# A change to a kernel

A Trainium2 kernel in raw Bass. Each change is traced through the code before it is run; then its result is given, and at the end why.

## The inputs

From the reference program:

~~~python
D_MODEL = 1024
BATCH = 1
SEQ = 512
DEPTH = 1
DEC_BATCH = 1
DEC_SEQ = 64
PAST_LEN = 512
CHUNK = 64
N_META = 16
QBLOCK = 128
EPS = 1e-6
D_SSM = 2 * D_MODEL
SSM_HEAD_DIM = 64
SSM_HEADS = D_SSM // SSM_HEAD_DIM
SSM_GROUPS = 8
SSM_HPG = SSM_HEADS // SSM_GROUPS
D_STATE = 128
CONV_W = 4
D_CONV = D_SSM + 2 * SSM_GROUPS * D_STATE
ATTN_HEADS = 16
ATTN_HEAD_DIM = 64
D_ATTN = ATTN_HEADS * ATTN_HEAD_DIM
D_FF = 2816
OFF_XBC = D_SSM
OFF_DT = OFF_XBC + D_CONV
OFF_Q = OFF_DT + SSM_HEADS
OFF_K = OFF_Q + D_ATTN
OFF_V = OFF_K + D_ATTN
OFF_F = OFF_V + D_ATTN
OFF_GS = OFF_F + ATTN_HEADS
OFF_GA = OFF_GS + D_MODEL
D_IN_PROJ = OFF_GA + D_MODEL
kernel_name = 'fox_ssd_gated_hybrid_stream'
~~~

The reference program's inputs, by name, type and shape:

~~~text
x_prompt: float32 [1, 512, 1024]
x_sample: float32 [1, 64, 1024]
cache_k: float32 [1, 1, 512, 16, 64]
cache_v: float32 [1, 1, 512, 16, 64]
cache_logf: float32 [1, 1, 512, 16]
state_ssm: float32 [1, 1, 32, 64, 128]
state_conv: float32 [1, 1, 3, 4096]
meta_tokens: float32 [16, 1024]
norm_ffn1: float32 [1, 1024]
ffn1_w_in: float32 [1, 1024, 5632]
ffn1_w_out: float32 [1, 2816, 1024]
norm_mix: float32 [1, 1024]
w_in: float32 [1, 1024, 11312]
conv_w: float32 [1, 4, 4096]
conv_b: float32 [1, 4096]
dt_bias: float32 [1, 32]
a_log: float32 [1, 32]
d_skip: float32 [1, 32]
f_bias: float32 [1, 16]
ssm_norm: float32 [1, 2048]
w_br_ssm: float32 [1, 2048, 1024]
w_br_attn: float32 [1, 1024, 1024]
w_out: float32 [1, 1024, 1024]
norm_ffn2: float32 [1, 1024]
ffn2_w_in: float32 [1, 1024, 5632]
ffn2_w_out: float32 [1, 2816, 1024]
norm_final: float32 [1024]
~~~

## The kernel

This version passes the check below. Parts that the changes do not touch are left out, as marked.

~~~python
from contextlib import ExitStack, contextmanager
import concourse.bass as bass
from concourse import mybir
F32 = mybir.dt.float32
F32R = mybir.dt.float32r
BF16 = mybir.dt.bfloat16
ALU = mybir.AluOpType
ACT = mybir.ActivationFunctionType
AX = mybir.AxisListType
P = 128
D = 1024
SAMPLE = 64
# ... lines 13 to 17 left out
KT = D // P
# ... lines 19 to 29 left out
OFF_K = OFF_Q + D
OFF_V = OFF_K + D
OFF_F = OFF_V + D
OFF_GS = OFF_F + HEADS
OFF_GA = OFF_GS + D
# ... lines 35 to 38 left out
TILES = 5
ROWS = [128, 128, 128, 128, TOK - 512]
HALF = TOK // 2
BANK = 512
PC_CONVW, PC_CONVB, PC_NORM, PC_SSMN, PC_STATE, PC_END = 0, 128, 160, 192, 208, 304
NORM_FFN1, NORM_MIX, NORM_FFN2, NORM_FINAL = range(4)
CS_ = 3
CP_ = CS_ + SAMPLE + 3
# ... lines 47 to 53 stand in the diff
DENSE = TOK - META
DENSE_ROWS = [128, 128, 128, 128, DENSE - 512]
class Count:
    def __init__(self, start=0):
        self.n, self.i, self.per = start, None, 0
    def __call__(self, more=0):
# ... lines 60 to 75 left out
class Duo:
    def __init__(self, ffn, q, into, part, n, fast, d, i, c):
# ... lines 78 to 80 left out
        self.last_into = into and n == PARTS[part][1] - 1
        self.nt = KT if into else PARTS[part][1]
        first = (PLAIN_IN[ffn] - 1 - q) % 2 == 0
        self.at = (2048 if first else 0) if into else (2560 if n % 2 else 0)
def duos_of(ffn):
    d, i, c, out = (FF_TILES - PLAIN_IN[0]) * ffn, FF_TILES * ffn, 0, []
    for part, (_, nt) in enumerate(PARTS):
# ... lines 88 to 95 left out
ADDED = 8 * len(PARTS)
# ... lines 97 to 155 left out
    before = {6: [("rows", 1, 0)] * (g == 0)}
# ... lines 157 to 173 left out
    for at, piece in enumerate(pieces(duos)):
# ... lines 175 to 188 left out
    at = [step[1:3] for step in order].index((0, 2))
# ... lines 190 to 192 left out
    for at, piece in enumerate(pieces(range(DUOS, DUOS + GATE_DUOS))):
# ... lines 194 to 242 left out
    before = PAST if t == 0 else t * P - SAMPLE
# ... lines 244 to 246 left out
def fox_ssd_hybrid_kernel(nc, x_prompt, x_sample, cache_k, cache_v, cache_logf, state_ssm, state_conv,
# ... lines 248 to 253 left out
    with ctx:
# ... lines 255 to 258 left out
        def both(name, shape, scope=ctx):
# ... lines 260 to 268 left out
        raw = sb("raw", [P, 2, KT, 256])
        wh = sb("wh", [P, 2, KT, 256], F32R)
        wl = sb("wl", [P, 2, KT, 256], F32R)
# ... lines 272 to 278 left out
        par = sb("par", [P, PC_END])
# ... lines 280 to 283 left out
        epsb = sb("epsb", [P, 1])
        rcol = sb("rcol", [P, 16])
# ... lines 286 to 308 left out
            F1["full"] = sb("full1", [P, 2, TOK], F32, s)
# ... lines 310 to 316 left out
        with ExitStack() as s:
            sb("xin_behind_hh", [P, (KT + 6) * TOK], F32, s)
            xin = sb("xin", [P, TILES, D], F32, s)
# ... lines 320 to 391 left out
            G2["full"] = sb("full2", [P, 2, DENSE], F32, s)
# ... lines 393 to 422 left out
        x_in = [sem("x_in0"), sem("x_in1")]
        dsk_in = sem("dsk_in")
        par_in, consts, par_T, par_ready = sem("par_in"), sem("consts"), sem("par_T"), sem("par_ready")
# ... lines 426 to 428 left out
        lin_out, act_free, dve_free = sem("lin_out"), sem("act_free"), sem("dve_free")
# ... lines 430 to 461 left out
        gk_ready, xt_first, xt_made = sem("gk_ready"), sem("xt_first"), sem("xt_made")
        xt_hi, xt_ready = sem("xt_hi"), sem("xt_ready")
        first_in, first_hi, first_split, space_part = sem("first_in"), sem("first_hi"), sem("first_split"), sem("space_part")
# ... lines 465 to 509 left out
        def first_half(w, j):
            return space(w, FFN_DUOS[0][0]).rearrange("p (k c) -> p k c", c=256)[:, :, j * P:(j + 1) * P]
# ... lines 512 to 519 left out
        def _(sp):
            st = Stream()
            def load(slot, parts):
                sp.wait_ge(split_done, st.duo(PRIMED - 1))
                for dst, src in parts:
                    sp.dma_start(dst, src).then_inc(raw_ready[slot], 16)
# ... lines 526 to 535 left out
            def ffn(e, win, wout, slots):
                for duo in FFN_DUOS[e]:
                    t0, nt = PARTS[duo.part]
                    s = slots[duo.q % 2]
                    if duo.into:
                        c = (t0 + duo.n) * P
                        if e == 0 and duo.q == 0:
                            sp.dma_start(r(s, 0, KT, 0, P), win[:, :, c:c + P]).then_inc(first_in, 16)
                            load(s, [(r(s, 0, 4, P, 256), win[:, 0:4, c + FF:c + FF + P]), (r(s, 4, KT, P, 256), win[:, 4:KT, c + FF:c + FF + P])])
                            continue
                        if e == 0 and duo.q == 1:
                            sp.dma_start(dsk[:, :], d_skip[0:1, :].to_broadcast([P, SSM_HEADS])).then_inc(dsk_in, 16)
                            sp.wait_ge(x_in[1], 16 * 5)
# ... lines 549 to 553 left out
            for dst, src in (
# ... lines 555 to 562 left out
                sp.dma_start(dst, src).then_inc(par_in, 16)
# ... lines 564 to 595 left out
            def store_rows(to_sample, to_prompt, c, src, s):
                to_s = to_sample[0, 0].rearrange("t h d -> t (h d)")[:, bass.ds(c, 256)]
                to_p = to_prompt[0, 0].rearrange("t h d -> t (h d)")[:, bass.ds(c, 256)]
                sp.dma_start(to_s, src[0:64, 0, :]).then_inc(s, 16)
                sp.dma_start(to_p[0:64], src[64:128, 0, :]).then_inc(s, 16)
                sp.dma_start(to_p[64:448].rearrange("(t p) c -> p t c", p=P), src[:, 1:4, :]).then_inc(s, 16)
                sp.dma_start(to_p[448:528], src[0:80, 4, :]).then_inc(s, 16)
            def mid(now, steps):
                for step in flat(steps):
# ... lines 605 to 633 left out
                    elif kind == "cst":
                        sp.wait_ge(cst_ready, i * 2 + (PRIMED + g + 1))
                        for k, dst in enumerate((conv_sample[0, 0], conv_prompt[0, 0])):
                            for c0, n, off in ((0, 256, i * 512 + 256 * g), (256, P, i * 256 + (D_SSM + P * g)),
                                               (384, P, i * 256 + (D_SSM + D + P * g))):
                                sp.dma_start(dst[:, bass.ds(off, n)], cst[:, k, c0:c0 + n]).then_inc(cst_out, 16)
                    elif kind == "s4":
# ... lines 641 to 644 left out
                        for k, dst in enumerate((ssm_sample, ssm_prompt)):
                            sp.dma_start(state_rows(dst, i * 2 + g), sto[:, 2 * k:2 * k + 2, :]).then_inc(sto_out, 16)
# ... lines 647 to 655 left out
                    elif kind == "cache":
                        sp.wait_ge(act_free, i * MID_OUTS + (KT + 1 + OUT_AT[7]))
# ... lines 658 to 683 left out
            for f in range(2, KT + 1, 2):
                c = slice((f - 2) * P, f * P)
# ... lines 686 to 694 left out
        def _(pool):
# ... lines 696 to 698 left out
                pool.wait_ge(gch, chain.up())
            def settle():
                pool.sem_inc(passed, 1)
            pool.sem_inc(z_used, PRIMED)
            def input_first(e, G, k):
                half, m, which = G["half"], 2 * k, (NORM_FFN1, NORM_FFN2)[e]
# ... lines 705 to 714 stand in the diff
                duos = FFN_DUOS[e]
                pool.wait_ge(*((ss_ready, 2) if e else (xt_made, 4)))
                if e == 0:
                    pool.wait_ge(sq_in, TILES)
                for duo in duos:
                    if not duo.fast:
                        continue
                    slot = slots[duo.s]
                    before = duos[duo.q - 2] if duo.q > 1 else None
                    pool.wait_ge(raw_ready[slot], raw_loads(duo, slots))
                    pool.wait_ge(wl_part, 2 * duo.d)
                    pool.tensor_tensor(G["sums"][:, 0, :].rearrange("p (k c) -> p k c", k=4), chunk(slot, 2, 1), chunk(slot, 2, 2), ALU.add)\
# ... lines 727 to 746 stand in the diff
                                    fill=-NEG, base=0, pattern=[[0, 2], [-1, P]], channel_multiplier=1))
            link(pool.memset(negmask[0:64, 0, 64:80], 0.0))
            link(pool.memset(mask01[:, :, :], 1.0))
            link(pool.affine_select(out=mask01[:, :, :], in_=mask01[:, :, :], compare_op=ALU.is_ge,
                                    fill=0.0, base=0, pattern=[[0, 2], [1, P]], channel_multiplier=-1))
            link(pool.memset(mask01[0:64, 0, 64:128], 0.0))
            link(pool.memset(scanm[:, :], 1.0))
# ... lines 754 to 760 stand in the diff
            ffn(0, F1, (0, 1))
            pool.wait_ge(dve_free, PRIMED + ADDED)
            pool.dma_start(h_spill, F1["h"][:, :, :].rearrange("p k t -> p (k t)")).then_inc(h_out, 16)
            for dst, src in ((clf[:, :, :], cache_logf[0, 0].rearrange("(a p) h -> p a h", p=P)),
                             (tcol[0:32, 0:1], dt_bias.rearrange("o h -> h o")),
                             (tcol[32:48, 0:1], f_bias.rearrange("o h -> h o")),
                             (tcol[0:32, 1:2], a_log.rearrange("o h -> h o"))):
                pool.dma_start(dst, src).then_inc(t_in, 16)
# ... lines 769 to 774 left out
            def split_quarter(slot, c, cols, other):
# ... lines 776 to 785 left out
                k = slice(2 * c, 2 * c + 2)
                ins = pool.tensor_tensor(wl[:, slot, k, 0:cols], raw[:, slot, k, 0:cols], wh[:, slot, k, 0:cols].bitcast(F32),
                                         ALU.subtract)
                if c == 3:
                    ins.then_inc(split_done, 1)
            def mid(now, steps):
                for step in flat(steps):
# ... lines 793 to 795 left out
                    if kind == "lin" and MID[g] == "z":
# ... lines 797 to 800 left out
                        pool.wait_ge(act_free, freed(i, step[1], t))
                        settle()
                        link(pool.tensor_scalar(zt[0:m, b, :], zt[0:m, b, :], 1.0, None, ALU.add))
                        pool.tensor_tensor(zs[0:m, g, t, :], zt[0:m, b, :], zr[0:m, b, :], ALU.mult).then_inc(z_used, 1)
                    elif kind == "lin" and MID[g] == "x" and step[2] == 0:
# ... lines 806 to 809 left out
                        hist = par[:, PC_STATE:PC_STATE + 96].rearrange("p (r t) -> p t r", r=3)
# ... lines 811 to 814 left out
                    elif kind == "s1":
# ... lines 816 to 821 left out
                        def by_column(dst, src):
                            return pool.tensor_tensor(dst[0:m, b, :].rearrange("p (h c) -> p h c", h=4), xv,
                                                      src.unsqueeze(2).to_broadcast([m, 4, HD]), ALU.mult)
# ... lines 825 to 849 left out
            for src, t0 in ((os_spill, 0), (os_spill, KT)):
                with looped(pool, 4, [], []) as i:
                    for b in range(2):
# ... lines 853 to 855 left out
                        for c0, c1 in KEPT:
                            pool.dma_start(G2["full"][:, b, to:to + c1 - c0],
# ... lines 858 to 871 left out
        def _(act):
            st = Stream()
            chain, full, roots, scaled = Count(), Count(), Count(), Count()
# ... lines 875 to 880 left out
            def split(slot, free_at, cols=256, nk=KT, to=None):
# ... lines 882 to 884 left out
                act.activation(wh[:, to, 0:nk, 0:cols], raw[:, slot, 0:nk, 0:cols], ACT.Copy).then_inc(hi_ready, 1)
            def split_quarter(slot, c, free_at, cols):
# ... lines 887 to 889 left out
                k = slice(2 * c, 2 * c + 2)
                act.activation(wh[:, slot, k, 0:cols], raw[:, slot, k, 0:cols], ACT.Copy).then_inc(hi_ready if c == 3 else hi_part, 1)
# ... lines 892 to 895 left out
            def square(m, to=None):
# ... lines 897 to 899 left out
                dst = G["ss"][:, :] if m == 0 else to[:, m % 2, :]
                act.activation(dst, G["h"][:, m, :], ACT.Square).then_inc(sq_ready, 1)
# ... lines 902 to 904 left out
            def root(b):
                act.wait_ge(ss_summed, roots.up())
                act.activation(in_quarters(G["rs"][:, :]), spare(b, half), ACT.Sqrt, scale=1.0 / D, bias=epsb[:, 0:1])\
                    .then_inc(root_ready, 1)
            def upper_g(dst, m, which, src):
                act.activation(dst[:, m, 0:2 * half], src, ACT.Copy, scale=par[:, PC_NORM + KT * which + m:PC_NORM + KT * which + m + 1])\
                    .then_inc(xhi_ready, 1)
            def gain(f):
                act.activation(weighted(f), G["h"][:, f, :], ACT.Copy,
                               scale=par[:, PC_NORM + KT * NORM_FINAL + f:PC_NORM + KT * NORM_FINAL + f + 1]).then_inc(sc_ready, 1)
            def scale_back(f):
                act.wait_ge(fin_T, PRIMED + f + 1)
                for t in range(TILES):
                    m = DENSE_ROWS[t]
                    ins = act.activation(ytok[0:m, t, f * P:(f + 1) * P], bank(2 * (f % 4), P, m, at=t * P), ACT.Copy,
                                         scale=rcol[0:m, t:t + 1])
                ins.then_inc(finb_ready, 1)
            def ffn(e, slots, b):
                last = e == 1
                half, duos = G["half"], FFN_DUOS[e]
                actb, full, hh = G["act"], G["full"], G["hh"]
                def upper_x(duo):
                    act.wait_ge(raw_ready[slots[duo.s]], raw_loads(duo, slots))
                    act.wait_ge(*place_free(duo, duos, 1))
                    act.activation(two_places(wh, 0), column(slots[duo.s], 1), ACT.Copy).then_inc(wh_part, 1)
                def upper_y(duo):
                    act.wait_ge(s4_made, duo.d + 1)
                    act.wait_ge(*place_free(duo, duos, 4))
                    act.activation(places(wh, 2, 3), G["sums"][:, :, :].rearrange("p s c -> p (s c)"), ACT.Copy).then_inc(wh_part, 1)
                def upper_z(duo):
                    act.wait_ge(s3_made, duo.d + 1)
                    act.wait_ge(*place_free(duo, duos, 6))
                    act.activation(two_places(wh, 5), column(slots[duo.s], 2), ACT.Copy).then_inc(hi_ready, 1)
                def upper_plain(duo):
                    act.wait_ge(raw_ready[slots[duo.s]], raw_loads(duo, slots))
                    act.wait_ge(*space_free(duo, duos))
                    act.activation(space(wh, duo), whole(duo, slots), ACT.Copy).then_inc(hi_ready, 1)
                def snap(duo, which):
                    n, before = duo.s, duos[duo.q - 2] if duo.q > 1 else None
                    act.wait_ge(prod_done, 7 * duo.d + (1, 3, 4, 6)[which])
                    if which == 0:
# ... lines 946 to 951 left out
                    elif which == 1 and before is not None and before.into:
                        act.wait_ge(hid_ready, before.i + 1)
                    dst = (halfway(actb[:, n, :], 1, half), halfway(full[:, n, :], 2, half),
                           halfway(actb[:, n, :], 2, half), halfway(full[:, n, :], 1, half))[which]
                    act.activation(dst, bank(duo.b + (1 if which == 1 else 3), half), ACT.Copy).then_inc(snap_ready, 1)
                def silu(duo):
                    act.wait_ge(a_ready, PRIMED + duo.i + 1)
                    act.activation(actb[:, duo.s, :], actb[:, duo.s, :], ACT.Silu).then_inc(gated, 1)
                def hidden_upper(duo):
                    act.wait_ge(hid_made, duo.i + 1)
                    act.activation(hh[:, duo.n, :], full[:, duo.s, :], ACT.Copy).then_inc(hid_hi, 1)
                st.uses[slots[0]].up(len(duos) // 2 - 1)
# ... lines 964 to 969 stand in the diff
                        act.activation(sq_junk[0:ROWS[t], t % 3, :], xin[0:ROWS[t], t, :], ACT.Square, accum_out=rcol[0:ROWS[t], t:t + 1])\
                            .then_inc(sq_in, 1)
                    act.wait_ge(sq_in, TILES)
                    act.activation(rcol[:, 0:4], rcol[:, 0:4], ACT.Sqrt, scale=1.0 / D, bias=epsb[:, 0:1])
                    act.activation(rcol[0:80, 4:5], rcol[0:80, 4:5], ACT.Sqrt, scale=1.0 / D, bias=epsb[0:80, 0:1]).then_inc(col_root, 1)
                    for k in range(4):
# ... lines 976 to 982 left out
                for duo in duos:
# ... lines 984 to 1013 left out
                    else:
# ... lines 1015 to 1024 left out
                        if duo.part < len(PARTS) - 1:
                            continue
                        for u in range(2):
                            m = 2 * duo.n + u
                            act.wait_ge(dve_free, added_by(duo, u))
                            if not last:
                                upper_g(xuh, m, NORM_MIX, G["h"][:, m, :])
                            square(m, full)
                            if last and m in (5, 6):
                                gain(2 * m - 10)
# ... lines 1035 to 1044 stand in the diff
            act.mul(parh[:, :], par[:, 0:PC_NORM], 0.5).then_inc(par_ready, 1)
            for f in range(KT):
# ... lines 1047 to 1053 stand in the diff
            act.wait_ge(act_free, KT)
            ffn(0, (0, 1), 0)
            split(1, st.out())
            act.wait_ge(ss_summed, roots.up())
            act.activation(rcol[:, 0:4], bank(7, 4, at=504), ACT.Sqrt, scale=1.0 / D, bias=epsb[:, 0:1])
            act.activation(rcol[0:80, 4:5], bank(7, 1, 80, at=508), ACT.Sqrt, scale=1.0 / D, bias=epsb[0:80, 0:1]).then_inc(root_ready, 1)
# ... lines 1060 to 1062 left out
            act.activation(in_halves(tx[:, :]), halves(0, 48), ACT.Copy).then_inc(act_free, 1)
            st.act.up()
            def stage(i, n):
# ... lines 1066 to 1075 left out
                if n < JOBS:
# ... lines 1077 to 1081 left out
                    act.activation(scores(t), scores(t), ACT.Exp, scale=-1.0, bias=mx[0:m, n % 4:n % 4 + 1],
                                   accum_out=rsum[0:m, n % 4:n % 4 + 1]).then_inc(p_ready, 1)
            def mid(now, steps):
                for step in flat(steps):
# ... lines 1086 to 1090 left out
                    elif kind == "lin":
# ... lines 1092 to 1095 left out
                        if k == "z":
                            zb = (g + t) % 2
                            act.wait_ge(z_used, i * 10 + (PRIMED + 5 * g + t - 1))
                            if steps is FIRST_STEPS:
                                act.wait_ge(rs_ready, roots())
                                act.activation(zt[0:m, zb, :], bank(b, 256, m), ACT.Tanh, scale=rcol[0:m, 8 + t:9 + t])
                                act.activation(zr[0:m, zb, :], bank(b, 256, m), ACT.Copy, scale=rcol[0:m, t:t + 1]).then_inc(act_free, 1)
                            else:
                                act.activation(zt[0:m, zb, :], bank(b, 256, m), ACT.Tanh, scale=0.5)
                                act.activation(zr[0:m, zb, :], bank(b, 256, m), ACT.Copy).then_inc(act_free, 1)
                        elif k in ("x", "bc"):
# ... lines 1107 to 1112 left out
                            act.activation(xp[:, j, CP_ + HALF - SAMPLE:CW], bank(b + 1, HALF), ACT.Copy).then_inc(act_free, 1)
                        elif k == "v":
                            act.activation(vt[0:m, t, :], bank(b, 256, m), ACT.Copy).then_inc(act_free, 1)
                        elif k in ("q0", "q1"):
                            p = int(k == "q1")
                            act.activation(in_halves(qz[0:HD, 2 * p, :]), halves(b)[0:HD], ACT.Copy, scale=-SCALE)
                            act.activation(in_halves(qz[HD:P, 2 * p + 1, :]), halves(b)[HD:P], ACT.Copy, scale=-SCALE).then_inc(act_free, 1)
                        elif k == "gate":
                            out = gates[:, 2 * (n - DUOS) + t, :]
                            act.activation(out[:, 0:SAMPLE], bank(b, SAMPLE), ACT.Tanh, scale=0.5)
                            act.activation(out[:, SAMPLE:HALF - META], bank(b, HALF - SAMPLE - META, at=SAMPLE + META), ACT.Tanh, scale=0.5)
                            act.activation(out[:, HALF - META:], bank(b + 1, HALF), ACT.Tanh, scale=0.5).then_inc(act_free, 1)
                        else:
                            act.activation(in_halves(kT[:, t, :]), halves(b), ACT.Copy).then_inc(act_free, 1)
# ... lines 1127 to 1132 left out
                    elif kind == "norm" and g < KT:
                        act.wait_ge(sc_ready, g + 1)
                        upper_g(xah, g, NORM_MIX, F1["full"][:, g % 2, :])
# ... lines 1136 to 1161 left out
                    elif kind == "tap0":
                        i, j = now + step[3], step[2]
                        act.wait_ge(hist_ready, i * 2 + (g + 1))
                        act.wait_ge(act_free, conv_in(i, g, j))
# ... lines 1166 to 1181 left out
                    elif kind == "s1":
# ... lines 1183 to 1197 left out
                        act.activation(eb[0:m, :, 0:m], eb[0:m, :, 0:m], ACT.Exp, scale=-1.0).then_inc(e_ready, 1)
# ... lines 1199 to 1208 left out
                    elif kind == "s3":
                        for j, b in enumerate((6, 4)):
# ... lines 1211 to 1213 left out
                            act.activation(yT[:, j, :], bank(b, TOK), ACT.Copy,
                                           scale=par[:, bass.ds(i * 4 + (PC_SSMN + 2 * g + j), 1)]).then_inc(yT_ready, 1)
# ... lines 1216 to 1246 left out
            def x_upper(dst, k, b):
# ... lines 1248 to 1250 left out
                act.activation(dst[:, bass.ds(k, 1), 0:2 * half], G["full"][:, b:b + 1, :], ACT.Copy).then_inc(xhi_ready, 1)
            for part, dst in enumerate((xah, G["xbh"], xah)):
                act.wait_ge(lin_out, st.out())
                loads = part < 2
                with looped(act, 2, st.all() + stage, [2, 1, 1, 4, 0, 4] + [2 * loads, 2 * loads]) as i:
                    for n, s in enumerate((1, 0)):
                        split(1 - s, st.out())
                        st.duo.up()
                        for u in range(2):
# ... lines 1260 to 1264 left out
                            else:
                                act.wait_ge(dve_free, PRIMED + st.dve())
                                act.activation(dst[:, bass.ds(m, 1), 0:2 * half], G["h"][:, bass.ds(m, 1), :], ACT.Copy).then_inc(xhi_ready, 1)
# ... lines 1268 to 1284 left out
            act.activation(rcol[0:64, 4:5], bank(7, 1, 64, at=508), ACT.Sqrt, scale=1.0 / D, bias=epsb[0:64, 0:1]).then_inc(root_ready, 1)
# ... lines 1286 to 1291 left out
        def _(dve):
            st = Stream()
            chain, full, xhi, nsplit = Count(), Count(), Count(), Count()
# ... lines 1295 to 1309 left out
            def lower_g(dst, hi, m, which):
                dve.wait_ge(xhi_ready, xhi.up())
                dve.scalar_tensor_tensor(out=dst[:, m, 0:2 * half], in0=G["h"][:, m, :],
                                         scalar=par[:, PC_NORM + KT * which + m:PC_NORM + KT * which + m + 1],
                                         in1=hi[:, m, 0:2 * half].bitcast(F32), op0=ALU.mult, op1=ALU.subtract).then_inc(x_ready, 1)
# ... lines 1315 to 1329 left out
            def add_to_h(m, b):
                dve.wait_ge(lin_out, st.out.up())
                hm = in_halves(G["h"][:, bass.ds(m, 1), :].rearrange("p o t -> p (o t)"))
                dve.scalar_tensor_tensor(out=hm, in0=halves(b, half=half), scalar=0.5, in1=hm, op0=ALU.mult, op1=ALU.add)\
                    .then_inc(dve_free, 1)
                st.dve.up()
            def input_sums(e, k):
                half, which, m = G["half"], (NORM_FFN1, NORM_FFN2)[e], 2 * k + 1
                g = par[:, PC_NORM + KT * which + m:PC_NORM + KT * which + m + 1]
                gk = (G["act"], G["full"])[k // 2][:, k % 2, :]
                t = [G["xtlf"][:, k, n, :] for n in range(4)]
                dve.wait_ge(xt_first, 4 * e + k + 1)
                for n, (out, of, less) in enumerate(((t[1], 2, t[0]), (t[2], 2, halfway(gk, 2, half)), (t[3], 1, t[1]))):
                    ins = dve.scalar_tensor_tensor(out=out, in0=halfway(G["h"][:, m, :], of, half), scalar=g, in1=less,
                                                   op0=ALU.mult, op1=ALU.subtract)
                    if n == 1:
                        link(ins)
                ins.then_inc(xt_made, 1)
            def input_lower(e, k):
                dve.wait_ge(xt_hi, 4 * e + k + 1)
                dve.tensor_tensor(G["xtl"][:, k, :, :], G["xtlf"][:, k, :, :], G["xth"][:, k, :, :].bitcast(F32), ALU.subtract).then_inc(xt_ready, 1)
            def ffn(e, slots):
                last = e == 1
                half, duos = G["half"], FFN_DUOS[e]
                actb, full, hh, hl, sums = G["act"], G["full"], G["hh"], G["hl"], G["sums"]
                rs = in_halves(G["rs"][:, :])
                def sum_2(duo):
                    dve.wait_ge(s1_made, duo.d + 1)
                    dve.tensor_tensor(sums[:, 1, :].rearrange("p (k c) -> p k c", k=4), sums[:, 0, :].rearrange("p (k c) -> p k c", k=4),
                                      chunk(slots[duo.s], 1, 1), ALU.subtract).then_inc(s2_made, 1)
                def sum_4(duo):
                    dve.wait_ge(s2_made, duo.d + 1)
                    dve.tensor_tensor(sums[:, 2, :].rearrange("p (k c) -> p k c", k=4), chunk(slots[duo.s], 1, 2),
                                      sums[:, 1, :].rearrange("p (k c) -> p k c", k=4), ALU.subtract).then_inc(s4_made, 1)
                def lower_x(duo):
                    dve.wait_ge(wh_part, 2 * duo.d + 1)
                    dve.tensor_tensor(two_places(wl, 0), column(slots[duo.s], 1), two_places(wh, 0).bitcast(F32), ALU.subtract).then_inc(wl_part, 1)
                def lower_y(duo):
                    dve.wait_ge(wh_part, 2 * duo.d + 2)
                    dve.tensor_tensor(places(wl, 2, 3), sums[:, :, :].rearrange("p s c -> p (s c)"), places(wh, 2, 3).bitcast(F32),
                                      ALU.subtract).then_inc(wl_part, 1)
                def lower_z(duo):
                    dve.wait_ge(hi_ready, nsplit.up())
                    dve.tensor_tensor(two_places(wl, 5), column(slots[duo.s], 2), two_places(wh, 5).bitcast(F32), ALU.subtract).then_inc(split_done, 1)
                def lower_plain(duo):
                    dve.wait_ge(hi_ready, nsplit.up())
                    dve.tensor_tensor(space(wl, duo), whole(duo, slots), space(wh, duo).bitcast(F32), ALU.subtract).then_inc(split_done, 1)
                def gate_a(duo):
                    a = in_halves(actb[:, duo.s, :])
                    if duo.fast:
# ... lines 1380 to 1382 left out
                        dve.tensor_tensor(a, a, rs, ALU.mult).then_inc(a_ready, 1)
                    else:
                        dve.wait_ge(lin_out, unit_out(duo, 0))
                        dve.tensor_tensor(a, halves(duo.b, half=half), rs, ALU.mult).then_inc(a_ready, 1)
                def gate_b(duo):
                    a, b = in_halves(actb[:, duo.s, :]), in_halves(full[:, duo.s, :])
                    if duo.fast:
# ... lines 1390 to 1394 left out
                        dve.tensor_tensor(b, b, a, ALU.mult).then_inc(hid_made, 1)
                    else:
                        dve.wait_ge(lin_out, unit_out(duo, 1))
                        dve.wait_ge(gated, duo.i + 1)
                        dve.tensor_tensor(b, halves(duo.b + 2, half=half), a, ALU.mult).then_inc(hid_made, 1)
                def hidden_lower(duo):
                    dve.wait_ge(hid_hi, duo.i + 1)
                    dve.tensor_tensor(hl[:, duo.n, :], full[:, duo.s, :], hh[:, duo.n, :].bitcast(F32), ALU.subtract).then_inc(hid_ready, 1)
                def add_out(duo, u):
                    hm, scaled = G["h"][:, 2 * duo.n + u, :], actb[:, u, :]
                    dve.wait_ge(lin_out, unit_out(duo, u))
                    link(dve.tensor_tensor(in_halves(scaled), halves(duo.b + 2 * u, half=half), rs, ALU.mult))
                    dve.scalar_tensor_tensor(out=hm, in0=scaled, scalar=0.5, in1=hm, op0=ALU.mult, op1=ALU.add).then_inc(dve_free, 1)
# ... lines 1408 to 1415 stand in the diff
                    for k in range(4):
                        input_lower(0, k)
                    dve.wait_ge(row_ready, 1)
                else:
                    input_lower(1, 3)
                    lower_x(duos[1])
                for duo in duos:
# ... lines 1423 to 1457 left out
                    else:
# ... lines 1459 to 1471 left out
                        for u in range(2):
                            m = 2 * duo.n + u
                            add_out(duo, u)
                            if duo.part == len(PARTS) - 1 and m:
                                if not last:
                                    lower_g(xul, xuh, m - 1, NORM_MIX)
                                gather(m - 1, full)
                st.out.up(UNITS[e])
                if not last:
                    dve.wait_ge(dve_free, st.dve(PRIMED))
                    lower_g(xul, xuh, KT - 1, NORM_MIX)
                gather(KT - 1, full)
# ... lines 1484 to 1501 stand in the diff
            dve.wait_ge(root_ready, roots.up())
            dve.reciprocal(rcol[:, 0:4], rcol[:, 0:4])
            link(dve.reciprocal(rcol[0:80, 4:5], rcol[0:80, 4:5]))
            dve.tensor_scalar(rcol[:, 8:12], rcol[:, 0:4], 0.5, None, ALU.mult)
            dve.tensor_scalar(rcol[0:80, 12:13], rcol[0:80, 4:5], 0.5, None, ALU.mult).then_inc(rs_ready, 1)
            def heads4(ap, m):
# ... lines 1508 to 1510 left out
            def stage(i, n):
                k = n - 2
                if k >= 0:
# ... lines 1514 to 1517 left out
                    dve.tensor_scalar(otok[0:m, t, HD * hh:HD * hh + HD], bank(7, HD, m, at=256),
                                      rinv[0:m, k % 4:k % 4 + 1], None, ALU.mult).then_inc(o_ready, 1)
                if n < JOBS:
# ... lines 1521 to 1530 left out
                    dve.tensor_tensor_reduce(out=scores(t), in0=bank(4, w, m, at=BANK - before), in1=bs, scale=1.0, scalar=LEAST,
                                             op0=ALU.add, op1=ALU.min, accum_out=mx[0:m, n % 4:n % 4 + 1]).then_inc(s_free, 1)
            def mid(now, steps):
                for step in flat(steps):
# ... lines 1535 to 1537 left out
                    elif kind == "norm":
                        if g < KT:
# ... lines 1540 to 1542 left out
                            dve.tensor_tensor(F1["full"][:, g % 2, :], F1["h"][:, g, :], F1["rs"][:, :], ALU.mult).then_inc(sc_ready, 1)
                        if g:
                            k = g - 1
                            dve.wait_ge(xhi_ready, xhi.up())
                            dve.scalar_tensor_tensor(out=xal[:, k, :], in0=F1["full"][:, k % 2, :],
                                                     scalar=par[:, PC_NORM + KT * NORM_MIX + k:PC_NORM + KT * NORM_MIX + k + 1],
                                                     in1=xah[:, k, :].bitcast(F32), op0=ALU.mult, op1=ALU.subtract).then_inc(x_ready, 1)
                    elif kind == "t1":
                        dve.wait_ge(act_free, KT + 1)
                        dve.wait_ge(rsb_ready, 1)
                        link(dve.tensor_tensor(tx[:, :], tx[:, :], F1["rs"][0:48, :], ALU.mult))
                        link(dve.tensor_scalar(tx[:, :], tx[:, :], tcol[:, 0:1], tcol[:, 2:3], ALU.add, ALU.mult))
                        dve.scalar_tensor_tensor(out=tb[:, :], in0=tx[:, :], scalar=-1.0, in1=tx[:, :], op0=ALU.mult, op1=ALU.min)\
                            .then_inc(t_dve, 1)
                    elif kind == "t2":
                        dve.wait_ge(t_act, 2)
                        dve.tensor_scalar(tcol[0:32, 3:4], tcol[0:32, 4:5], -1.0, None, ALU.mult)
                        link(dve.scalar_tensor_tensor(out=tx[:, :], in0=tx[:, :], scalar=0.0, in1=tb[:, :], op0=ALU.max, op1=ALU.add))
                        link(dve.tensor_scalar(tsteps[:, :], tx[:, :], tcol[:, 3:4], None, ALU.mult))
                        link(dve.tensor_tensor_scan(tsum[:, :], scanm[:, :], tsteps[:, :], 0.0, ALU.mult, ALU.add))
                    elif kind == "t2b":
                        for n, (c0, c1) in enumerate(CHUNKS):
                            ins = dve.tensor_scalar(tdec[:, c0:c1], tsum[0:32, c0:c1], -1.0, tsum[0:32, c1 - 1:c1], ALU.mult, ALU.add)
                        ins.then_inc(t_dve, 1)
                    elif kind == "t3":
# ... lines 1568 to 1571 left out
                        dve.tensor_tensor(tstack[64:96, :], tdec[:, :], tx[0:32, :], ALU.mult).then_inc(t_dve, 1)
                        link(dve.tensor_copy(tcm[:, :], tsum[32:48, 0:SAMPLE + META]))
                        dve.wait_ge(t_pe, 1)
                        link(dve.tensor_tensor_scan(tcs[:, 0:PAST], ones[0:16, 0:1].to_broadcast([16, PAST]), bank(5, PAST, 16), tcm[:, SAMPLE + META - 1:SAMPLE + META],
                                                    ALU.mult, ALU.add))
# ... lines 1577 to 1581 left out
                    elif kind == "split":
# ... lines 1583 to 1587 left out
                        if shared(g, c):
                            dve.wait_ge(hi_part, hparts())
                            k = slice(2 * c, 2 * c + 2)
                            ins = dve.tensor_tensor(wl[:, s, k, :], raw[:, s, k, :], wh[:, s, k, :].bitcast(F32), ALU.subtract)
# ... lines 1592 to 1617 left out
                    elif kind == "s1b":
# ... lines 1619 to 1621 left out
                        dve.tensor_tensor(cbm[0:m, 0:m], bank(5, m, m), mask01[0:m, min(t, 1), 0:m], ALU.mult).then_inc(cbm_ready, 1)
# ... lines 1623 to 1625 left out
                        dve.tensor_tensor(mb[0:m, tau % 2, :, 0:m], eb[0:m, :, 0:m],
                                          cbm[0:m, 0:m].unsqueeze(1).to_broadcast([m, 4, m]), ALU.mult).then_inc(m_ready, 1)
                    elif kind == "s2":
# ... lines 1629 to 1659 left out
                        dve.scalar_tensor_tensor(out=yg[0:m, t, :], in0=y1[0:m, :], scalar=0.5, in1=zs[0:m, g, t, :],
                                                 op0=ALU.mult, op1=ALU.mult).then_inc(yg_ready, 1)
# ... lines 1662 to 1686 left out
            G = G2
            dve.wait_ge(split_done, PRIMED + SPLITS_MIX + 4 * DUOS + GATE_DUOS)
            dve.wait_ge(act_free, KT + 1 + 4 * MID_OUTS + GATE_OUTS)
# ... lines 1690 to 1733 left out
            dve.reciprocal(rcol[0:64, 4:5], rcol[0:64, 4:5]).then_inc(rs_ready, 1)
            dve.wait_ge(rs_ready, roots())
            for f in BY_DVE:
# ... lines 1737 to 1740 left out
                dve.tensor_scalar(ytok[0:64, 4, f * P:(f + 1) * P], pv[0:64, 4, :], rcol[0:64, 4:5], None, ALU.mult).then_inc(fin_ready, 1)
        @block.tensor
        def _(pe):
            st = Stream()
            xr, full, hid, roots = Count(), Count(), Count(), Count()
# ... lines 1746 to 1784 left out
            def ffn(e, G, sums, opening=lambda at: None, closing=None):
# ... lines 1786 to 1827 left out
                for duo in duos:
# ... lines 1829 to 1833 left out
                    else:
                        pe.wait_ge(first_split, 1)
# ... lines 1836 to 1856 left out
            G = F1
            pe.wait_ge(consts, 1)
# ... lines 1859 to 1862 left out
            def feature_tile(f):
                if f % 4 == 0:
                    pe.wait_ge(x_in[f // 4], 16 * 5)
                if f >= 3:
                    pe.wait_ge(act_free, f - 2)
# ... lines 1868 to 1870 left out
            def opening(at):
                if at % 3 == 2 and at // 3 + 3 < KT:
                    feature_tile(at // 3 + 3)
                if at == 3 * KT - 1:
                    pe.wait_ge(act_free, KT)
            feature_tile(0)
            feature_tile(1)
            pe.wait_ge(par_ready, 1)
# ... lines 1879 to 1922 left out
            def turn_probs(i, k):
# ... lines 1924 to 1931 left out
                for b in range(key_blocks(t)):
                    kw = P if b < 4 or t == 0 else ROWS[4]
                    src = p0[:, b * P:b * P + P] if t == 0 else pp[0:m, t % 2, b * P:b * P + kw]
# ... lines 1935 to 1946 left out
            def mid(i, steps):
                for step in steps:
# ... lines 1949 to 1951 left out
                    elif kind == "lin":
# ... lines 1953 to 1960 left out
                        if n == 0 and t == 0:
                            pe.wait_ge(act_free, st.act(-1))
                        elif steps is FIRST_STEPS and (n, t) in ((0, 3), (1, 0)):
                            pe.wait_ge(act_free, st.act(-3))
                        else:
                            pe.wait_ge(act_free, st.act(-1))
# ... lines 1967 to 2001 left out
                    elif kind == "cst":
                        pe.wait_ge(act_free, conv_in(i, g, 3))
# ... lines 2004 to 2061 left out
                    elif kind == "enter":
                        pe.wait_ge(act_free, i * MID_OUTS + (KT + 1 + MID_OUTS))
# ... lines 2064 to 2090 left out
            pe.wait_ge(act_free, st.act())
# ... lines 2092 to 2147 left out
~~~

## The check

Each version is built for the chip and then run in the instruction-level simulator with its race detector on. The run must end, and the outputs must be finite and agree with the reference within bounds. A version can fail by a data race, a semaphore race, a deadlock, NaN or inf, wrong values, a read of memory that it has not written, or a refusal by the build. The simulator fills memory that was never written with NaN and refuses most reads of bytes that still belong to an earlier tile. The race detector takes semaphore waits and drains, with what follows from them, as order. Queue order serves between TensorE's matmuls and transposes, except in the row-tile case below; on another engine it does not order a compute instruction's write after an earlier compute instruction's read, whatever the distance. It also counts as data races, when nothing orders them, two engines on one PSUM bank and 32-partition quadrant, reads included; two matmuls from different row tiles of one tiling mode into one bank and quadrant; and two Pool instructions in which different Q7 cores both read or both write the same 16 partitions, the cores being counted from each operand's start partition. A wait on an engine's compute instruction covers its earlier compute instructions. Most reads of SBUF or PSUM bytes last written under another tensor's name are refused, padding included.

## Change 1, to the kernel above

~~~diff
--- before.py
+++ after.py
@@ -47,7 +47,7 @@
 CW = CP_ + PROMPT
 CO = CW - 3
 CHUNKS = [(0, 64), (64, 128), (128, 256), (256, 384), (384, 512), (512, TOK)]
-PARTS = [(0, 6), (6, 6), (12, 6), (18, 4)]
+PARTS = [(0, 4), (4, 6), (10, 6), (16, 6)]
 PLAIN_IN = (3, 1)
 FF_TILES = FF // P
 KEPT = [(0, SAMPLE), (SAMPLE + META, TOK)]
@@ -705,10 +705,8 @@
                 gk = (G["act"], G["full"])[k // 2][:, k % 2, :]
                 if e:
                     pool.wait_ge(dve_free, PRIMED + base_added[1] - KT + m + 1)
-                else:
-                    pool.wait_ge(act_free, m + 1)
-                pool.tensor_scalar(gk, G["h"][:, m, :], par[:, PC_NORM + KT * which + m:PC_NORM + KT * which + m + 1], None, ALU.mult)\
-                    .then_inc(gk_ready, 1)
+                    pool.tensor_scalar(gk, G["h"][:, m, :], par[:, PC_NORM + KT * which + m:PC_NORM + KT * which + m + 1], None, ALU.mult)\
+                        .then_inc(gk_ready, 1)
                 pool.wait_ge(gk_ready, 4 * e + k + 1)
                 pool.tensor_tensor(G["xtlf"][:, k, 0, :], halfway(gk, 2, half), halfway(gk, 1, half), ALU.subtract).then_inc(xt_first, 1)
             def ffn(e, G, slots):
@@ -727,20 +725,11 @@
                         .then_inc(s1_made, 1)
                     pool.wait_ge(s2_made, duo.d + 1)
                     pool.tensor_tensor(chunk(slot, 2, 1), chunk(slot, 1, 1), chunk(slot, 2, 1), ALU.subtract).then_inc(s3_made, 1)
-            def input_half(n):
-                c = slice(n * D // 2, (n + 1) * D // 2)
-                for dst, src in ((xin[0:64, 0, c], x_sample[0, :, c]), (xin[64:80, 0, c], meta_tokens[:, c]),
-                                 (xin[80:128, 0, c], x_prompt[0, 0:48, c]),
-                                 (xin[:, 1:4, c], x_prompt[0, 48:432, c].rearrange("(t p) c -> p t c", p=P)),
-                                 (xin[0:80, 4, c], x_prompt[0, 432:512, c])):
-                    pool.dma_start(dst, src).then_inc(x_in[n], 16)
-            input_half(0)
             link(pool.memset(ident[:, :], 0.0))
             link(pool.affine_select(out=ident[:, :], in_=ident[:, :], compare_op=ALU.not_equal, fill=1.0,
                                     base=0, pattern=[[-1, P]], channel_multiplier=1))
             pool.memset(epsb[:, :], EPS)
             pool.memset(ones[:, :], 1.0).then_inc(consts, 1)
-            input_half(1)
             pool.tensor_copy(identb[:, :], ident[:, :])
             link(pool.memset(negmask[:, :, :], 0.0))
             link(pool.affine_select(out=negmask[:, :, :], in_=negmask[:, :, :], compare_op=ALU.is_ge,
@@ -754,7 +743,6 @@
             for c0, _ in CHUNKS:
                 pool.memset(scanm[0:32, c0:c0 + 1], 0.0)
             pool.memset(scanm[32:48, 64:65], 0.0).then_inc(consts, 1)
-            pool.wait_ge(par_ready, 1)
             pool.wait_ge(consts, 2)
             for k in range(4):
                 input_first(0, F1, k)
@@ -964,6 +952,9 @@
                 st.uses[slots[1]].up(len(duos) // 2)
                 if not last:
                     upper_plain(duos[1])
+                    for k in range(4):
+                        gain_1 = par[:, PC_NORM + KT * NORM_FFN1 + 2 * k:PC_NORM + KT * NORM_FFN1 + 2 * k + 1]
+                        act.activation((actb, full)[k // 2][:, k % 2, :], G["h"][:, 2 * k, :], ACT.Copy, scale=gain_1).then_inc(gk_ready, 1)
                     for t in range(TILES):
                         if t > 2:
                             act.wait_ge(sq_in, t - 2)
@@ -1035,10 +1026,15 @@
                                 gain(2 * m - 9)
                 st.dve.up(ADDED)
                 st.out.up(UNITS[e])
+            for n in range(2):
+                c = slice(n * D // 2, (n + 1) * D // 2)
+                for dst, src in ((xin[:, 1:4, c], x_prompt[0, 48:432, c].rearrange("(t p) c -> p t c", p=P)),
+                                 (xin[0:80, 4, c], x_prompt[0, 432:512, c]), (xin[0:64, 0, c], x_sample[0, :, c]),
+                                 (xin[80:128, 0, c], x_prompt[0, 0:48, c]), (xin[64:80, 0, c], meta_tokens[:, c])):
+                    act.dma_start(dst, src).then_inc(x_in[n], 16)
             G = F1
             act.wait_ge(consts, 1)
-            act.wait_ge(first_in, 16)
-            act.activation(first_half(wh, 0), raw[:, 0, :, 0:P], ACT.Copy).then_inc(first_hi, 1)
+            act.activation(rcol[:, 15:16], epsb[:, 0:1], ACT.Copy)
             act.wait_ge(par_T, 1)
             act.activation(par[:, :], bank(3, PC_END), ACT.Copy).then_inc(par_ready, 1)
             act.wait_ge(par_ready, 1)
@@ -1047,7 +1043,10 @@
                 act.wait_ge(lin_out, f + 1)
                 upper_g(xah, f, NORM_FFN1, bank(turned(f), TOK))
                 act.activation(G["h"][:, f, :], bank(turned(f), TOK), ACT.Copy).then_inc(act_free, 1)
-                if f == 3:
+                if f == 0:
+                    act.wait_ge(first_in, 16)
+                    act.activation(first_half(wh, 0), raw[:, 0, :, 0:P], ACT.Copy).then_inc(first_hi, 1)
+                if f == 4:
                     act.wait_ge(raw_ready[0], 32)
                     st.uses[0].up()
                     act.activation(first_half(wh, 1), raw[:, 0, :, P:256], ACT.Copy).then_inc(hi_ready, 1)
@@ -1408,8 +1407,8 @@
                     st.dve.up()
                 if not last:
                     lower_plain(duos[1])
-                    input_sums(0, 2)
-                    input_sums(0, 3)
+                    for k in range(4):
+                        input_sums(0, k)
                     dve.wait_ge(col_root, 1)
                     link(dve.reciprocal(rcol[:, 0:4], rcol[:, 0:4]))
                     dve.reciprocal(rcol[0:80, 4:5], rcol[0:80, 4:5]).then_inc(col_ready, 1)
@@ -1484,18 +1483,17 @@
             roots, squares, hparts = Count(), Count(), Count()
             dve.wait_ge(consts, 1)
             G = F1
-            dve.wait_ge(first_hi, 1)
-            dve.tensor_tensor(first_half(wl, 0), raw[:, 0, :, 0:P], first_half(wh, 0).bitcast(F32), ALU.subtract).then_inc(first_split, 1)
             dve.wait_ge(par_ready, 1)
             for m in range(KT):
                 dve.wait_ge(act_free, m + 1)
                 lower_g(xal, xah, m, NORM_FFN1)
+                if m == 0:
+                    dve.wait_ge(first_hi, 1)
+                    dve.tensor_tensor(first_half(wl, 0), raw[:, 0, :, 0:P], first_half(wh, 0).bitcast(F32), ALU.subtract).then_inc(first_split, 1)
                 if m == 4:
                     dve.wait_ge(hi_ready, nsplit.up())
                     dve.tensor_tensor(first_half(wl, 1), raw[:, 0, :, P:256], first_half(wh, 1).bitcast(F32), ALU.subtract)\
                         .then_inc(split_done, 1)
-                if m in (3, 5):
-                    input_sums(0, (m - 3) // 2)
             ffn(0, (0, 1))
             split(1)
             st.out.up()
~~~

### Trace

1. The hunks in order.
 - `PARTS`: the four-tile part moves from last to first. This touches `Duo.nt`, `at`, `last_into`, and the `hh`/`hl` index `duo.n`.
 - Pool `input_first`: for e = 0 the `gk` product and the `act_free` wait go.
 - Pool: `input_half(0)` and `input_half(1)` go (`x_in`, `xin`), and so does `pool.wait_ge(par_ready, 1)`.
 - ACT `ffn`: four `gk` Copy activations into `act`/`full`, incrementing `gk_ready`.
 - ACT start: ten `act.dma_start` into `xin`, and a Copy into `rcol[:, 15:16]`. `first_hi` moves behind f = 0, and the second half's upper split moves from f = 3 to f = 4.
 - DVE: `input_sums(0, 0..3)` all run after `lower_plain(duos[1])`. `first_split` moves behind m = 0.

2. PARTS counts. Starts are 0, 4, 10, 16 and sizes 4, 6, 6, 6, sum 22, contiguous. Duos per FFN are 22 into and 4·4 out = 38. With e = 0, q runs: into 0-3, out 4-7, into 8-13, out 14-17, into 18-23, out 24-27, into 28-33, out 34-37. Every part starts at an even q, so slot parity and n parity stay aligned. `ADDED = 8 * len(PARTS)` stays 32. `PLAIN_IN` (3, 1) still falls inside part 0. Fast duos stay at 19 and 21, so the `prod_done` total is unchanged. Counts close.

3. Weight space. A slot pair has 2·8·256 = 4096 columns. An out duo with nt = 6 takes 1536: 0..1536 or 2560..4096. With nt = 4 it takes 0..1024 or 2560..3584. Both sizes occurred before, so no range exceeds 4096. `space_free` and `place_free` are in left-out lines; they receive `duo` and `duos`.

4. Part 0 of FFN 0 now has one fast duo, q = 3, which is also the last into. In `snap`, `before = duos[1]`, which is into, so which = 1 waits `hid_ready >= before.i + 1 = 2`. That comes from `hidden_lower(duos[1])`, which precedes it. The following out duo q = 4 is a fast-to-plain step, as 5 to 6 was. No printed line requires two fast duos in a row.

5. The last part now has n up to 5 while ACT writes `xuh` through `upper_g(xuh, m, NORM_MIX, ...)` and DVE writes `xul`. Do these share bytes with `hh[:, 4:6]` or `hl[:, 4:6]`, which PE still reads for later out duos? The same question applies to `weighted(f)` in FFN 1. The allocations of `xuh`, `xul`, `hh`, `hl` and `weighted` are left out, so this stays an open risk and not a finding. The `hh` index maximum of 5 was used before.

6. `xin` loads. Each half issues five DMAs, each 16, so `x_in[n]` reaches 80. PE waits `x_in[f // 4], 16 * 5` at f = 0 and f = 4; SP waits `x_in[1]` for 80. The full sum is waited for, so early per-engine increments of one DMA cannot satisfy it (the Trainium skill's DMA page says only the full count means landed). Rows: 0..64, 64..80, 80..128 of tile 0, tiles 1-3 and 80 rows of tile 4 are covered in both halves. The copies are F32 with no cast or accumulate printed, legal from ACT. ACT issues them first, behind no wait, so no cycle arises.

7. `rcol[:, 15:16]` reads `epsb`. Pool writes it before the `ones` memset that increments `consts`, and ACT waits `consts >= 1`. Column 15 is inside [P, 16]. Printed users take columns 0..4 and 8..12. It closes.

8. Opening order. PE transposes f = 0, ACT evicts it (`act_free` 1), then waits `first_in` 16, an SP DMA independent of ACT. DVE at m = 0 runs `lower_g`, then waits `first_hi`, which ACT sends right after f = 0. PE waits `first_split` before the first product. `par_ready` and `lin_out` 1 do not depend on `first_split`, because `feature_tile(0)` precedes it. No cycle.

9. Middle trip, f = 4. PE issues `feature_tile(4)` at `at` = 5; its waits are `x_in[1]` 80 and `act_free` 2. ACT at f = 4 sends `act_free` 5, then waits `raw_ready[0]` 32 (two DMAs), then sends `hi_ready`. DVE at m = 4 waits `act_free` 5, runs `lower_g`, waits that `hi_ready` and sends `split_done`. ACT goes on to f = 5, whose tile PE issues at `at` = 8, needing only `act_free` 3. Last, f = 7: issued at `at` = 14, needing `act_free` 5. PE at `at` = 23 waits `act_free` 8. Closed.

10. New `gk` writes. ACT waits `act_free, KT` before `ffn`, so its own h[:, 0], h[:, 2], h[:, 4], h[:, 6] writes are complete, and `par` is covered by `par_ready`. Destinations are `actb` 0, 1 and `full` 0, 1, the same addresses `input_first` and `input_sums` read. Copy with a [P, 1] scale is legal on ACT. Could the squares that follow damage `gk`? They write `sq_junk` and `rcol`. Before the change the k = 2 and 3 `gk` sat in `full` while those squares ran with no printed order, so overlap there would already have raced. For `act` the placement of `sq_junk` is left out.

11. Does `gk_ready` race? ACT raises it to 4. Pool waits 1..4 for e = 0. For e = 1 Pool adds its own 5..8, each after having waited for 4. No wait can be met by another engine's increment.

12. Readers of `gk`. Pool waits `gk_ready` k + 1, writes `xtlf[:, k, 0]` and sends `xt_first`. DVE waits `xt_first`, so it is ordered behind ACT's `gk` write, and reads odd h after `act_free` 8. t[1] is protected by `link(ins)` before n = 2 reads it.

13. Later writes over `gk` and h. `gate_a` of duo 0 writes `actb` on DVE, where queue order does not cover an earlier read. `input_lower(0, k)` waits `xt_hi` k + 1 first. ACT's wait between `xt_made` and `xt_hi` is left out, but its read of `xtlf` needs `xt_made`, and that closes DVE's reads. Pool's reads close through `xt_first`; ACT's h reads close through `gk_ready` and `xt_first` before `add_out`.

14. Deadlock in the tail of the setup: ACT does `upper_plain(duos[1])`, gains, squares, `col_root`. DVE does `lower_plain(duos[1])`, then waits `xt_first`, fed by Pool from the gains, then `col_root`. `col_root` needs only `sq_in`, which ACT raises itself. Pool waits `xt_made` 4, then `sq_in` 5. All are reached. Duo 1's space is 0..2048, disjoint from duo 0 at 2048..4096.

15. Removed Pool waits. With `par_ready` and `act_free` gone, the e = 0 Pool path reads only `gk`, whose wait implies both. For e = 1 `par` is read after `dve_free` waits, which lie far behind `par_ready`.

16. Weighing. No printed line yields a fault. The riskiest new access is ACT's `gk` write into `act`/`full`, closed by `pool.wait_ge(gk_ready, 4 * e + k + 1)` and `dve.wait_ge(xt_first, 4 * e + k + 1)`. The residual doubt is the six-tile last part against unseen aliases. The forecast is a pass.

Verdict before the run: it passes the check (chance of passing: 70 in 100).

### Result

The version passed the check. It also gave the right result on a Trainium2 chip.

## Why change 1 passed

A near version failed with a data race:

~~~text
RaceCondition: Serialization hazard (Pool instruction with Q7 core 0 writing SBUF partitions 32-47 then Pool instruction with Q7 core 2 writing SBUF partitions 32-47): the earlier instruction is Pool instruction #24 and engine Pool is only synchronized with Pool instructions through #17 when the current instruction issues; two Q7 cores both reading, or both writing, the same 16 SBUF partitions at the same time can corrupt data and hang the Pool engine (seen on trn2 hardware). Make the Pool engine wait for the earlier instruction's completion before it issues the current one.
Earlier instruction:
[cut]
~~~

From that version to this one:

~~~diff
--- before.py
+++ after.py
@@ -744,4 +744,5 @@
                 pool.memset(scanm[0:32, c0:c0 + 1], 0.0)
             pool.memset(scanm[32:48, 64:65], 0.0).then_inc(consts, 1)
+            pool.wait_ge(consts, 2)
             for k in range(4):
                 input_first(0, F1, k)
~~~

The fragile place is the Pool queue just before `input_first`. `pool.memset(scanm[32:48, 64:65], 0.0).then_inc(consts, 1)` starts at partition 32, so Q7 core 0 writes partitions 32-47. The next Pool compute instruction is now the subtraction into `G["xtlf"][:, k, 0, :]`. If that tile starts at partition 0, core 2 writes those same partitions. Pool queue order does not hold the second core back.

`pool.wait_ge(consts, 2)` keeps it right. The first increment of `consts` rides on the `ones` memset and the second on the `scanm[32:48]` memset, so the value 2 needs that memset complete. The wait on `gk_ready` cannot replace it: for e = 0 ACT raises that semaphore, and the printed ACT path waits only for `consts` 1.

The near version differs by this one line. Its message names core 0, then core 2, on partitions 32-47, with Pool instruction #24 unfinished and Pool synchronized only through #17. The cut message does not name the lines, but the count fits: if #17 is the linked `scanm[:, :]` memset, the six memsets over `CHUNKS` are #18 to #23 and the `scanm[32:48]` memset is #24. The next Pool compute instruction in the code is the first `xtlf` subtraction. The rule comes from the stated check and the message.

The trace in hindsight. The forecast was right. The trace still misses the place that decides the case. Step 15 weighs the removed Pool waits only by the data read ("reads only `gk`, whose wait implies both"). It never asks which Q7 core wrote partitions 32-47 in the preceding memset, and never uses the kept `pool.wait_ge(consts, 2)`. Step 16 therefore names another access as riskiest; its two waits do order the `gk` data.

Steps 3, 5, 10 and 13 rested partly on left-out lines: the space waits, the `xuh`/`hh` aliases, the place of `sq_junk`, and ACT's wait before `xt_hi`. The pass settles them for the check, and the chip run gave the right result. The part and DMA counts, 38 duos and 80 per `x_in`, recount correctly.

To carry over. When waits beside a Pool instruction that starts at a nonzero partition are moved or removed, count the Q7 cores from each operand's start partition. Then check that Pool waits for that instruction's completion, or drains, before the next Pool instruction in which a different Q7 core also reads, or also writes, the same 16 partitions.
